# A change to a kernel

A Trainium2 kernel in Tile. Each change is traced through the code before it is run; then its result is given, and at the end why.

## The inputs

From the reference program:

~~~python
D_MODEL = 2048
BATCH = 1
SEQ = 256
DEPTH = 1
PLE_DIM = 256
MIX_W = D_MODEL
HGRN_W = MIX_W // 2
CONV_W = MIX_W - HGRN_W
HGRN_HEAD_DIM = 128
HGRN_HEADS = HGRN_W // HGRN_HEAD_DIM
HGRN_CHUNK = 64
CONV_K = 3
CONV_GROUPS = 8
D_FF = 5632
EPS = 1e-6
MIX_IN = 4 * HGRN_W + 3 * CONV_W
SPLITS = [HGRN_W, 2 * HGRN_W, 3 * HGRN_W, 4 * HGRN_W,
          4 * HGRN_W + CONV_W, 4 * HGRN_W + 2 * CONV_W]
kernel_name = "hymba_hgrn2_shortconv_macaron"
_first_inputs = setup_inputs
_narrow_inputs = setup_inputs
~~~

The reference program's inputs, by name, type and shape:

~~~text
x: float32 [1, 256, 2048]
p: float32 [1, 1, 256, 256]
norm_ffn1: float32 [1, 2048]
ffn1_gate: float32 [1, 2048, 5632]
ffn1_up: float32 [1, 2048, 5632]
ffn1_down: float32 [1, 5632, 2048]
norm_mix: float32 [1, 2048]
w_in: float32 [1, 2048, 7168]
conv_w: float32 [1, 3, 1024]
hgrn_lb_logits: float32 [2, 1024]
hgrn_norm: float32 [1, 128]
conv_norm: float32 [1, 1024]
w_out: float32 [1, 2048, 2048]
norm_ffn2: float32 [1, 2048]
ffn2_gate: float32 [1, 2048, 5632]
ffn2_up: float32 [1, 2048, 5632]
ffn2_down: float32 [1, 5632, 2048]
norm_ple: float32 [1, 2048]
w_ple: float32 [1, 256, 2048]
w_ple_gate: float32 [1, 2048, 2048]
norm_final: float32 [2048]
~~~

## The kernel

This version passes the check below.

~~~python
from contextlib import ExitStack
import concourse.bass as bass
import concourse.tile as tile
from concourse import mybir
from concourse._compat import with_exitstack
F32 = mybir.dt.float32
F32R = mybir.dt.float32r
I32 = mybir.dt.int32
AF = mybir.ActivationFunctionType
ALU = mybir.AluOpType
PSUM = bass.MemoryType.PSUM
P = 128
T = 256
T2 = 2 * T
NB = 16
NF = 44
NH = 8
EPS = 1e-6
MAGIC = float(0x5F3759DF)
STAGES = (2, 8, 32)
HW = 2 * NH
NM = 64 + 192 * len(STAGES)
C_FFN1, C_MIX, C_FFN2, C_PLE, C_FIN = 0, 16, 32, 48, 64
C_HN, C_CN, C_CW, C_LB, C_SEL, C_ID = 80, 81, 89, 113, 129, 139
NCST = C_ID + P
RAW_BUFS = 3
LOAD_AHEAD = 3
SPLIT_AHEAD = 2
class Step:
    def __init__(self, src, nk, mm, epi=None):
        self.src, self.nk, self.mm, self.epi = src, nk, mm, epi
        self.hooks = []
        self.before = self.after = None
@with_exitstack
def kernel_body(
    ctx: ExitStack, tc: tile.TileContext,
    xT, pT, cst_d, masks_d, w_first, w1g, w1u, w1d, w_in, w_i, w_out, w2g, w2u, w2d, w_pe, w_pg, out,
):
    nc = tc.nc
    V, A, TE = nc.vector, nc.scalar, nc.tensor
    const = ctx.enter_context(tc.tile_pool(name="const", bufs=1))
    wpool = ctx.enter_context(tc.tile_pool(name="wpool", bufs=4))
    tmp = ctx.enter_context(tc.tile_pool(name="tmp", bufs=2))
    psum = ctx.enter_context(tc.tile_pool(name="psum", bufs=8, space=PSUM))
    hT = const.tile([P, NB, T], F32, name="hT")
    xs = const.tile([P, NB, T2], F32R, name="xs")
    cst = const.tile([P, NCST], F32, name="cst")
    ones = const.tile([P, P], F32, name="ones")
    ones_r = const.tile([P, P], F32R, name="ones_r")
    sel = const.tile([P, 2 * P], F32R, name="sel")
    acc = const.tile([P, T], F32, name="acc")
    rb = const.tile([P, T], F32, name="rb")
    rt = const.tile([P, 2], F32, name="rt")
    lb = const.tile([P, NH], F32, name="lb")
    oml = const.tile([P, NH], F32, name="oml")
    ident = cst[:, C_ID:C_ID + P]
    def tt(shape=(P, T), dtype=F32, tag="t", bufs=6):
        return tmp.tile(list(shape), dtype, tag=tag, name=tag, bufs=bufs)
    def new_raw(s):
        s.raw = wpool.tile([P, NB, P], F32, tag="raw", name="raw", bufs=RAW_BUFS)
    def new_parts(s):
        s.half = s.nk // 2
        s.parts = [tuple(wpool.tile([P, NB // 2, P], F32R, tag=t, name=t) for t in ("hi", "lo"))
                   for _ in range(2)]
    def load_piece(s, a, b):
        nc.sync.dma_start(s.raw[:, a:b, :], s.src[:, a:b, :])
    def split_piece(s, a, b):
        hi, lo = s.parts[a // s.half]
        r, sl = s.raw[:, a:b, :], slice(a % s.half, a % s.half + b - a)
        A.activation(hi[:, sl, :], r, AF.Copy)
        V.tensor_tensor(lo[:, sl, :], r, hi[:, sl, :].bitcast(F32), ALU.subtract)
    def load(s, n=1):
        new_raw(s)
        for i in range(n):
            load_piece(s, i * s.nk // n, (i + 1) * s.nk // n)
    def split(s):
        new_parts(s)
        for k0 in (0, s.half):
            split_piece(s, k0, k0 + s.half)
    def product(hi, lo, m, ps, first, last):
        if not first:
            TE.matmul(ps[:, T:], lo, m[:, :T], start=False, stop=False)
        TE.matmul(ps, hi, m, start=first, stop=last)
        if first:
            TE.matmul(ps[:, T:], lo, m[:, :T], start=False, stop=False)
    def product_one(hi, lo, m, ps, first, last):
        TE.matmul(ps[:, :T], lo, m[:, :T], start=first, stop=False)
        TE.matmul(ps[:, :T], hi, m[:, T:], start=False, stop=False)
        TE.matmul(ps[:, :T], hi, m[:, :T], start=False, stop=last)
    def weights(s, k):
        hi, lo = s.parts[k // s.half]
        return hi[:, k % s.half, :], lo[:, k % s.half, :]
    def products(s, ps, rhs, start=True, stop=True, ks=None, one=False):
        ks = range(s.nk) if ks is None else ks
        f = product_one if one else product
        for i, k in enumerate(ks):
            f(*weights(s, k), rhs(k), ps, start and i == 0, stop and i == len(ks) - 1)
    def new_ps():
        return psum.tile([P, T2], F32, tag="ps", name="ps")
    def halves(ps):
        t = tt()
        A.activation(t, ps[:, T:], AF.Copy)
        V.tensor_tensor(t, ps[:, :T], t, ALU.add)
        return t
    def scaled(ps, dst=None):
        t = halves(ps)
        dst = t if dst is None else dst
        V.tensor_tensor(dst, t, rb, ALU.mult)
        return dst
    def sig(src):
        s = tt(tag="s", bufs=3)
        A.activation(s, src, AF.Sigmoid)
        return s
    def two(dst, src):
        A.activation(dst[:, :T], src, AF.Copy)
        V.tensor_tensor(dst[:, T:], src, dst[:, :T].bitcast(F32), ALU.subtract)
    def two_scaled(dst, src, col):
        A.activation(dst[:, :T], src, AF.Copy, scale=col)
        V.scalar_tensor_tensor(dst[:, T:], src, col, dst[:, :T].bitcast(F32), ALU.mult, ALU.subtract)
    def rsqrt(dst, v):
        V.tensor_scalar(dst.bitcast(I32), v.bitcast(I32), -0.5, MAGIC, ALU.mult, ALU.add)
        for _ in range(3):
            t = tt(shape=dst.shape)
            V.scalar_tensor_tensor(t, v, -0.5, dst, ALU.mult, ALU.mult)
            V.tensor_tensor(t, t, dst, ALU.mult)
            V.scalar_tensor_tensor(dst, t, 1.5, dst, ALU.add, ALU.mult)
    def square_sum(j):
        if j == 0:
            A.activation(acc, hT[:, 0, :], AF.Square)
        else:
            t = tt()
            A.activation(t, hT[:, j, :], AF.Square)
            V.tensor_tensor(acc, acc, t, ALU.add)
    def prep(j, c_gain):
        two_scaled(xs[:, j, :], hT[:, j, :], cst[:, c_gain + j:c_gain + j + 1])
    def row_scale():
        ps = new_ps()
        TE.matmul(ps[:, :T], ones, acc, start=True, stop=True)
        v = tt()
        V.tensor_scalar(v, ps[:, :T], 1.0 / (NB * P), EPS, ALU.mult, ALU.add)
        rsqrt(rb, v)
    def token_sum(ps, src, i, first, last):
        TE.matmul(ps[i][:, 0:1], src[:, i * P:(i + 1) * P], ones[:, 0:1], start=first, stop=last)
    def token_scale(ps):
        v = tt(shape=(P, 2), tag="v2", bufs=1)
        for i in range(2):
            V.tensor_scalar(v[:, i:i + 1], ps[i][:, 0:1], 1.0 / (NB * P), EPS, ALU.mult, ALU.add)
        rsqrt(rt, v)
    def residual(ps, j, c, c_gain, one=False):
        if one:
            V.scalar_tensor_tensor(hT[:, j, :], ps[:, :T], c, hT[:, j, :], ALU.mult, ALU.add)
            prep(j, c_gain)
            square_sum(j)
            return
        t = tt()
        A.activation(t, ps[:, T:], AF.Copy, scale=c)
        V.tensor_tensor(t, hT[:, j, :], t, ALU.add)
        V.scalar_tensor_tensor(hT[:, j, :], ps[:, :T], c, t, ALU.mult, ALU.add)
        prep(j, c_gain)
        square_sum(j)
    steps = []
    def at(i, f):
        steps[i].hooks.append(f)
    def add(*a, **k):
        steps.append(Step(*a, **k))
        return len(steps) - 1
    st = {}
    def gemm_in(epi, one=False):
        def mm(s):
            s.ps = new_ps()
            products(s, s.ps, lambda k: xs[:, k, :], one=one)
        return mm, (lambda s: epi(s.ps))
    def ffn(wg, wu, wd, c_next):
        def g_epi(ps):
            g = scaled(ps)
            s = sig(g)
            V.tensor_tensor(g, g, s, ALU.mult)
            st["g"] = g
        def u_epi(f):
            def epi(ps):
                u = scaled(ps)
                V.tensor_tensor(u, u, st["g"], ALU.mult)
                two(st["hid"][:, f, :], u)
            return epi
        i0 = len(steps)
        for f in range(NF):
            add(wg[f], NB, *gemm_in(g_epi))
            add(wu[f], NB, *gemm_in(u_epi(f)))
        def open_hid(s):
            st["pool"] = ExitStack()
            pool = st["pool"].enter_context(tc.tile_pool(name="hidp", bufs=1))
            st["hid"] = pool.tile([P, NF, T2], F32R, name="hid")
        def close_hid(s):
            st["pool"].close()
        steps[i0].before = open_hid
        for j in range(NB):
            for ci, (k0, n) in enumerate(((0, 16), (16, 16), (32, 12))):
                def mm(s, ci=ci, k0=k0, j=j):
                    if ci == 0:
                        st["d"] = new_ps()
                    products(s, st["d"], lambda k: st["hid"][:, k0 + k, :], start=ci == 0, stop=ci == 2,
                             one=j == NB - 1)
                epi = (lambda s, j=j: residual(st["d"], j, 0.5, c_next, j == NB - 1)) if ci == 2 else None
                add(wd[j][:, k0:k0 + n, :], n, mm, epi)
        steps[-1].after = close_hid
        return i0
    def mixer():
        i0 = len(steps)
        m = {}
        def open_mix(s):
            st["pool"] = ExitStack()
            m1 = st["pool"].enter_context(tc.tile_pool(name="mix1", bufs=1))
            m["Y"] = m1.tile([P, NH, T], F32, name="Y")
            m["Q"] = m1.tile([P, NH, T], F32, name="Q")
            m["masks"] = m1.tile([P, NM], F32, name="masks")
            m["m1"] = m1
            m["ub"] = [m1.tile([P, T + 2], F32, name=f"ub{i}") for i in range(2)]
            nc.sync.dma_start(m["masks"], masks_d)
            for u in m["ub"]:
                nc.gpsimd.memset(u[:, 0:2], 0.0)
            st["hg"] = ExitStack()
            m2 = st["hg"].enter_context(tc.tile_pool(name="mix2", bufs=1))
            m["K"] = m2.tile([P, NH, T], F32, name="K")
            m["f"] = m2.tile([P, NH * T], F32, name="f")
            m["t12"] = m2.tile([P, NH * T // 8], F32, name="t12")
            m["tot"] = [m2.tile([P, NH * T // n], F32, name=f"tot{n}") for n in (*STAGES, P)]
            m["V"] = m2.tile([P, 2, NH, P], F32, name="V")
            m["S"] = m2.tile([P, NH, 3, P], F32, name="S")
            m["M"] = m2.tile([P, HW, 192], F32, name="M")
            nc.gpsimd.memset(m["S"], 0.0)
        def close_hgrn():
            st["hg"].close()
            st["outp"] = ExitStack()
            m3 = st["outp"].enter_context(tc.tile_pool(name="mix3", bufs=1))
            m["out"] = m3.tile([P, NB, T2], F32R, name="mixout")
        def i_mm(kc):
            def mm(s):
                if kc == 0:
                    st["iv"] = new_ps(), new_ps()
                for k in range(4):
                    hi, lo = (t[:, 4 * (k % 2):4 * (k % 2) + 4, :].rearrange("p a c -> p (a c)")
                              for t in s.parts[k // 2])
                    for w, ps in enumerate(st["iv"]):
                        x = xs[:, 4 * kc + k, :]
                        x_hi, x_lo = x[:, w * P:(w + 1) * P], x[:, T + w * P:T + (w + 1) * P]
                        TE.matmul(ps, x_lo, hi, start=kc == 0 and k == 0, stop=False)
                        TE.matmul(ps, x_hi, lo, start=False, stop=False)
                        TE.matmul(ps, x_hi, hi, start=False, stop=kc == 3 and k == 3)
            return mm
        def i_epi(h0):
            for w, ps in enumerate(st["iv"]):
                A.activation(m["V"][:, w, h0:h0 + 4, :].rearrange("p h v -> p (h v)"), ps, AF.Copy,
                             scale=rt[:, w:w + 1])
        def q_of(h):
            return m["M"][:, 2 * h:2 * h + 2, :P]
        def windows(a):
            return a.rearrange("p (w t) -> p w t", w=2)
        def q_epi(h):
            def epi(ps):
                z = scaled(ps)
                V.tensor_tensor(q_of(h), windows(z), windows(sig(z)), ALU.mult)
            return epi
        def f_epi(h):
            def epi(ps):
                z = scaled(ps)
                s = sig(z)
                f = m["f"][:, h * T:(h + 1) * T]
                V.tensor_scalar(f, s, oml[:, h:h + 1], lb[:, h:h + 1], ALU.mult, ALU.add)
                A.activation(m["K"][:, h, :], f, AF.Copy, scale=-1.0, bias=1.0)
                V.tensor_tensor(windows(m["Q"][:, h, :]), q_of(h), windows(f), ALU.mult)
            return epi
        def pairs(a):
            return a.rearrange("p (b two) -> p b two", two=2)
        def base_moving():
            q = pairs(m["Q"].rearrange("p h t -> p (h t)"))
            A.activation(m["M"][:, :, P:], q[:, :, 1].rearrange("p (w b) -> p w b", w=HW), AF.Copy)
        def base_scores(h):
            ps = new_ps().rearrange("p (w t) -> p w t", w=2)
            for w in range(2):
                TE.matmul(ps[:, w, :192], m["K"][:, h, w * P:(w + 1) * P], m["M"][:, 2 * h + w, :],
                          start=True, stop=True)
            V.copy_predicated(m["S"][:, h, 0::2, :],
                              ident.bitcast(I32).unsqueeze(1).broadcast_to([P, 2, P]), ps[:, :, :P])
            V.copy_predicated(m["S"][:, h, 0::2, 1::2],
                              m["masks"][:, :64].bitcast(I32).unsqueeze(1).broadcast_to([P, 2, 64]),
                              ps[:, :, P:192])
        def base_update():
            f = pairs(m["f"])
            q = pairs(m["Q"].rearrange("p h t -> p (h t)"))
            k = pairs(m["K"].rearrange("p h t -> p (h t)"))
            V.tensor_tensor(q[:, :, 1], q[:, :, 1], f[:, :, 0], ALU.mult)
            V.tensor_tensor(m["tot"][0], f[:, :, 0], f[:, :, 1], ALU.mult)
            V.tensor_tensor(k[:, :, 0], k[:, :, 0], f[:, :, 1], ALU.mult)
        def fours(a, L):
            return a.rearrange("p h t -> p (h t)").rearrange("p (b j l) -> p b j l", j=4, l=L)
        def stage_moving(si):
            L = STAGES[si]
            n, nb = NH * T // (4 * L), P // (4 * L)
            t = m["tot"][si].rearrange("p (b j) -> p b j", j=4)
            t12 = m["t12"][:, :n]
            q = m["Q"].rearrange("p h (w t) -> p (h w) t", w=2).rearrange("p w (b j l) -> p w b j l", j=4, l=L)
            M = m["M"]
            A.activation(M[:, :, :96].rearrange("p w (b l) -> p w b l", b=nb),
                         q[:, :, :, 1:4, :].rearrange("p w b j l -> p w b (j l)"), AF.Copy)
            V.tensor_tensor(t12, t[:, :, 1], t[:, :, 2], ALU.mult)
            V.tensor_tensor(M[:, :, 160:].rearrange("p w (b l) -> p w b l", b=nb), q[:, :, :, 3, :],
                            t12.rearrange("p (w b) -> p w b", w=HW).unsqueeze(3).broadcast_to([P, HW, nb, L]),
                            ALU.mult)
            d2 = M[:, :, 96:160].rearrange("p w (b j l) -> p w b j l", b=nb, j=2)
            tw = m["tot"][si].rearrange("p (w b j) -> p w b j", w=HW, j=4)
            for j in range(2):
                V.tensor_tensor(d2[:, :, :, j, :], q[:, :, :, 2 + j, :],
                                tw[:, :, :, 1 + j:2 + j].broadcast_to([P, HW, nb, L]), ALU.mult)
        def stage_factors(si):
            n = NH * T // (4 * STAGES[si])
            t = m["tot"][si].rearrange("p (b j) -> p b j", j=4)
            t12 = m["t12"][:, :n]
            F = m["f"][:, :6 * n].rearrange("p (b j) -> p b j", j=6)
            A.activation(F[:, :, 0::5], t[:, :, 0::3], AF.Copy)
            V.tensor_tensor(F[:, :, 1::3], t[:, :, 0::2], t[:, :, 1::2], ALU.mult)
            V.tensor_tensor(F[:, :, 2:4], t[:, :, 0::3], t12.unsqueeze(2).broadcast_to([P, n, 2]), ALU.mult)
            V.tensor_tensor(m["tot"][si + 1], F[:, :, 1], F[:, :, 4], ALU.mult)
        def stage_scores(si, h):
            L = STAGES[si]
            nb = P // (4 * L)
            ps = new_ps().rearrange("p (w t) -> p w t", w=2)
            for w in range(2):
                TE.matmul(ps[:, w, :192], m["K"][:, h, w * P:(w + 1) * P], m["M"][:, 2 * h + w, :],
                          start=True, stop=True)
            c = 0
            for d in (1, 2, 3):
                n = 32 * (4 - d)
                dst = m["S"][:, h, 0::2, :].rearrange("p w (b l) -> p w b l", b=nb)[:, :, :, d * L:]
                msk = m["masks"][:, 64 + 192 * si + c:64 + 192 * si + c + n].bitcast(I32)
                V.copy_predicated(
                    dst, msk.rearrange("p (b l) -> p b l", b=nb).unsqueeze(1).broadcast_to([P, 2, nb, n // nb]),
                    ps[:, :, c:c + n].rearrange("p w (b l) -> p w b l", b=nb))
                c += n
        def stage_update(si, which):
            L = STAGES[si]
            n = NH * T // (4 * L)
            F = m["f"][:, :6 * n].rearrange("p (b j) -> p b j", j=6)
            a = fours(m[which], L)
            a = a[:, :, 1:4, :] if which == "Q" else a[:, :, 0:3, :]
            F = F[:, :, 0:3] if which == "Q" else F[:, :, 3:6]
            V.tensor_tensor(a, a, F.unsqueeze(3).broadcast_to([P, n, 3, L]), ALU.mult)
        def cross():
            for h0 in range(0, NH, 4):
                ps = new_ps().rearrange("p (h t) -> p h t", h=4)
                for h in range(4):
                    TE.matmul(ps[:, h, :], m["K"][:, h0 + h, :P], m["Q"][:, h0 + h, P:],
                              start=True, stop=True)
                A.activation(m["S"][:, h0:h0 + 4, 1, :], ps, AF.Copy)
        def pv(h0):
            ps = new_ps().rearrange("p (h t) -> p h t", h=2)
            for i in range(2):
                h = h0 + i
                TE.matmul(ps[:, i, :], m["V"][:, 0, h, :], m["S"][:, h, 0:2, :], start=True, stop=False)
                TE.matmul(ps[:, i, P:], m["V"][:, 1, h, :], m["S"][:, h, 2, :], start=False, stop=True)
            A.activation(m["Q"][:, h0:h0 + 2, :], ps, AF.Copy)
        def sq_parts(src):
            sq = tt()
            A.activation(sq, src, AF.Square)
            d = m["m1"].tile([P, T2], F32R, tag="sq", name="sq", bufs=2)
            two(d, sq)
            return d
        def stat(key, g, d, first, last):
            if first:
                st[key] = new_ps()
            e = sel[:, P - g:2 * P - g]
            TE.matmul(st[key][:, :T], e, d[:, :T], start=first, stop=False)
            TE.matmul(st[key][:, :T], e, d[:, T:], start=False, stop=last)
        def stat_done(key):
            v = tt()
            V.tensor_scalar(v, st[key][:, :T], 1.0 / P, EPS, ALU.mult, ALU.add)
            r = tt()
            rsqrt(r, v)
            rs = st["rs", key] = m["m1"].tile([P, T], F32R, tag="rs", name="rs", bufs=2)
            A.activation(rs, r, AF.Copy)
            V.tensor_scalar(r, r, cst[:, C_SEL + 9:C_SEL + 10], None, ALU.mult)
            V.scalar_tensor_tensor(rs, rs.bitcast(F32), cst[:, C_SEL + 8:C_SEL + 9], r, ALU.mult, ALU.add)
        def norm_rows(key, g):
            d = m["m1"].tile([P, T], F32R, tag="nr", name="nr", bufs=4)
            A.activation(d, st["rs", key].bitcast(F32), AF.Copy, scale=cst[:, C_SEL + g:C_SEL + g + 1])
            st["nr" + key, g] = d
        def norm(key, g, t):
            ps = new_ps()
            TE.matmul(ps[:, :T], ones_r, st["nr" + key, g], start=True, stop=True)
            V.tensor_tensor(t, ps[:, :T], t, ALU.mult)
        def c_epi(ps):
            st["c"] = scaled(ps)
        def v_epi(c):
            def epi(ps):
                u = m["ub"][c % 2]
                t = halves(ps)
                V.tensor_tensor(t, t, st["c"], ALU.mult)
                V.tensor_tensor(u[:, 2:], t, rb, ALU.mult)
                y = m["Y"][:, c, :]
                w = [cst[:, C_CW + j * NH + c:C_CW + j * NH + c + 1] for j in range(3)]
                V.tensor_scalar(y, u[:, 0:T], w[0], None, ALU.mult)
                V.scalar_tensor_tensor(y, u[:, 1:T + 1], w[1], y, ALU.mult, ALU.add)
                V.scalar_tensor_tensor(y, u[:, 2:T + 2], w[2], y, ALU.mult, ALU.add)
            return epi
        def b_epi(c):
            def epi(ps):
                t = scaled(ps)
                y = m["Y"][:, c, :]
                V.tensor_tensor(y, y, t, ALU.mult)
                st["sqy", c] = sq_parts(y)
            return epi
        def g_epi(h):
            def epi(ps):
                z = scaled(ps)
                s = sig(z)
                V.scalar_tensor_tensor(z, z, cst[:, C_HN:C_HN + 1], s, ALU.mult, ALU.mult)
                V.tensor_tensor(z, z, m["Q"][:, h, :], ALU.mult)
                two(m["out"][:, h, :], z)
            return epi
        for h0 in (0, 4):
            for kc in range(4):
                add(w_i[h0 + kc], NB, i_mm(kc), (lambda s, h0=h0: i_epi(h0)) if kc == 3 else None)
        for h in range(NH):
            add(w_in[h], NB, *gemm_in(q_epi(h)))
            add(w_in[NH + h], NB, *gemm_in(f_epi(h)))
        c0 = len(steps)
        for c in range(NH):
            add(w_in[5 * NH + c], NB, *gemm_in(c_epi))
            add(w_in[6 * NH + c], NB, *gemm_in(v_epi(c)))
            add(w_in[4 * NH + c], NB, *gemm_in(b_epi(c)))
        g0 = len(steps)
        for h in range(NH):
            add(w_in[3 * NH + h], NB, *gemm_in(g_epi(h)))
        steps[i0].before = open_mix
        def rt_hook():
            ps = new_ps(), new_ps()
            for i in range(2):
                token_sum(ps, acc, i, True, True)
            token_scale(ps)
        at(i0, rt_hook)
        at(c0, base_moving)
        for h in range(NH):
            at(c0 + 1 + h // 4, lambda h=h: base_scores(h))
        at(c0 + 2, base_update)
        k = c0 + 3
        for si in range(len(STAGES)):
            at(k, lambda si=si: stage_moving(si))
            if si:
                at(k, lambda si=si: stage_update(si - 1, "K"))
            at(k, lambda si=si: stage_factors(si))
            for h in range(NH):
                at(k + 1 + h // 4, lambda si=si, h=h: stage_scores(si, h))
            at(k + 1, lambda si=si: stage_update(si, "Q"))
            k += 3
        at(k - 1, lambda: stage_update(len(STAGES) - 1, "K"))
        at(k, cross)
        for h0 in range(0, NH, 2):
            def pv2(h0=h0):
                pv(h0)
                for h in (h0, h0 + 1):
                    st["sqo", h] = sq_parts(m["Q"][:, h, :])
            def stats2(h0=h0):
                for h in (h0, h0 + 1):
                    stat("o", h, st["sqo", h], h == 0, h == NH - 1)
            at(k + 1 + h0 // 2, pv2)
            at(k + 3 + h0 // 2, stats2)
        k += 6
        at(k, close_hgrn)
        at(k, lambda: stat_done("o"))
        for h in range(NH):
            at(k + 2 + h // 2, lambda h=h: norm_rows("o", h))
            at(k + 3 + h // 2, lambda h=h: norm("o", h, m["Q"][:, h, :]))
        assert k + 3 < g0
        def conv_out(key, c):
            y = m["Y"][:, c, :]
            norm(key, c, y)
            two_scaled(m["out"][:, NH + c, :], y, cst[:, C_CN + c:C_CN + c + 1])
        for c in range(NH):
            key = "y0" if c < 4 else "y1"
            at(c0 + 3 * c + 4, lambda c=c, key=key: stat(key, c, st["sqy", c], c % 4 == 0, c % 4 == 3))
            if c < 4:
                at(k + 1 + c, lambda c=c: norm_rows("y0", c))
                at(k + 2 + c, lambda c=c: conv_out("y0", c))
            else:
                at(g0 + 3 + c // 6, lambda c=c: norm_rows("y1", c))
                at(g0 + 4 + c // 6, lambda c=c: conv_out("y1", c))
        at(k - 2, lambda: stat_done("y0"))
        at(g0 + 1, lambda: stat_done("y1"))
        order = [*range(8, 16), *range(8)]
        for j in range(NB):
            def mm(s, j=j):
                s.ps = new_ps()
                products(s, s.ps, lambda k: m["out"][:, k, :], ks=order, one=j == NB - 1)
            add(w_out[j], NB, mm, lambda s, j=j: residual(s.ps, j, 1.0, C_FFN2, j == NB - 1))
        def close_mix(s):
            st["outp"].close()
            st["pool"].close()
        steps[-1].after = close_mix
        return i0
    def ple():
        i0 = len(steps)
        m = st["ple"] = {}
        def open_ple(s):
            st["pool"] = ExitStack()
            p1 = m["pool"] = st["pool"].enter_context(tc.tile_pool(name="ple1", bufs=1))
            m["p"] = p1.tile([P, 2, T], F32, name="p")
            m["px"] = p1.tile([P, 2, T2], F32R, name="px")
            m["w"] = p1.tile([P, NB, 2 * P], F32, name="wpe")
            m["pe"] = p1.tile([P, NB, T], F32, name="pe")
            m["hg"] = p1.tile([P, NB, T], F32, name="hg")
            nc.sync.dma_start(m["p"], pT)
            for j in (0, 8):
                nc.sync.dma_start(m["w"][:, j:j + 8, :], w_pe[:, j:j + 8, :])
        def p_parts():
            for k in range(2):
                two(m["px"][:, k, :], m["p"][:, k, :])
        def pe_parts(j):
            hi = m["pool"].tile([P, 2, 2 * P], F32R, tag="pwh", name="pwh", bufs=2)
            lo = m["pool"].tile([P, 2, 2 * P], F32R, tag="pwl", name="pwl", bufs=2)
            w = m["w"][:, j:j + 2, :]
            A.activation(hi, w, AF.Copy)
            V.tensor_tensor(lo, w, hi.bitcast(F32), ALU.subtract)
            st["pw", j] = hi, lo
        def pe_mm(j):
            hi, lo = st["pw", j - j % 2]
            ps = new_ps()
            for k in range(2):
                sl = slice(k * P, (k + 1) * P)
                product(hi[:, j % 2, sl], lo[:, j % 2, sl], m["px"][:, k, :], ps, k == 0, k == 1)
            t = tt()
            A.activation(t, ps[:, T:], AF.Copy)
            V.tensor_tensor(m["pe"][:, j, :], ps[:, :T], t, ALU.add)
        def gate_epi(j):
            def epi(ps):
                s = st["s", j] = m["pool"].tile([P, T], F32, tag="sg", name="sg", bufs=4)
                if j < NB - 1:
                    A.activation(s, scaled(ps), AF.Sigmoid)
                    return
                token_sums_first()
                z, sq, h, pe = tt(), tt(), hT[:, j, :], m["pe"][:, j, :]
                for i in range(2):
                    a = slice(i * P, (i + 1) * P)
                    V.tensor_tensor(z[:, a], ps[:, a], rb[:, a], ALU.mult)
                    A.activation(s[:, a], z[:, a], AF.Sigmoid)
                for i in range(2):
                    a = slice(i * P, (i + 1) * P)
                    V.tensor_tensor(s[:, a], s[:, a], pe[:, a], ALU.mult)
                    V.tensor_tensor(h[:, a], h[:, a], s[:, a], ALU.add)
                    A.activation(sq[:, a], h[:, a], AF.Square)
                    token_sum(st["ts"], sq, i, False, True)
                A.activation(m["hg"][:, j, :], h, AF.Copy, scale=cst[:, C_FIN + j:C_FIN + j + 1])
            return epi
        def token_sums_first():
            st["ts"] = new_ps(), new_ps()
            for i in range(2):
                token_sum(st["ts"], acc, i, True, False)
        def gated(j):
            s, h = st["s", j], hT[:, j, :]
            V.tensor_tensor(s, s, m["pe"][:, j, :], ALU.mult)
            V.tensor_tensor(h, h, s, ALU.add)
            square_sum(j)
            A.activation(m["hg"][:, j, :], h, AF.Copy, scale=cst[:, C_FIN + j:C_FIN + j + 1])
        for j in range(NB):
            add(w_pg[j], NB, *gemm_in(gate_epi(j), one=j == NB - 1))
        at(i0, p_parts)
        for j in range(0, NB, 2):
            at(i0 + 1 + j // 2, lambda j=j: pe_parts(j))
            for d in range(2):
                at(i0 + 2 + j // 2, lambda j=j + d: pe_mm(j))
        for j in range(NB - 1):
            at(i0 + max(j, 2 + j // 2), lambda j=j: gated(j))
        steps[i0].before = open_ple
        return i0
    i_f1 = ffn(w1g, w1u, w1d, C_MIX)
    i_mix = mixer()
    i_f2 = ffn(w2g, w2u, w2d, C_PLE)
    i_ple = ple()
    scale_at = {i_f1 + 4, i_mix, i_f2, i_ple}
    late = []
    nc.sync.dma_start(cst, cst_d)
    for i in range(2):
        steps[i].src = w_first[i]
        new_raw(steps[i])
        new_parts(steps[i])
    pieces = [(k, k + 2) for k in range(0, NB, 2)]
    for a, b in pieces:
        nc.sync.dma_start(hT[:, a:b, :], xT[:, a:b, :])
        load_piece(steps[a // 8], 2 * (a % 8), 2 * (a % 8) + 4)
    load(steps[2], 2)
    V.memset(ones, 1.0)
    A.activation(ones_r, ones, AF.Copy)
    selz = tt(shape=(P, T))
    V.memset(selz, 0.0)
    V.memset(selz[:, P:P + 1], 1.0)
    V.memset(selz[:, P + NH:P + NH + 1], 1.0)
    A.activation(sel, selz, AF.Copy)
    for i in range(2):
        steps[i].ps = new_ps()
    with tc.manual_schedule():
        for a, b in pieces:
            s = steps[a // 8]
            for j in range(a, b):
                prep(j, C_FFN1)
            split_piece(s, 2 * (a % 8), 2 * (a % 8) + 4)
            for k in range(a, b):
                for i in range(2):
                    product(*weights(s, 2 * (k % 8) + i), xs[:, k, :], steps[i].ps, k == 0, k == NB - 1)
        split(steps[2])
        load(steps[3])
        split(steps[3])
        sums = acc, rb
        for j in range(NB):
            sq = sums[j] if j < 2 else tt()
            A.activation(sq, hT[:, j, :], AF.Square)
            if j >= 2:
                V.tensor_tensor(sums[j % 2], sums[j % 2], sq, ALU.add)
        V.tensor_tensor(acc, acc, rb, ALU.add)
    def prologue():
        mx, e0, e1 = (tt(shape=(P, NH), tag="lbt", bufs=3) for _ in range(3))
        l0, l1 = cst[:, C_LB:C_LB + NH], cst[:, C_LB + NH:C_LB + 2 * NH]
        V.tensor_tensor(mx, l0, l1, ALU.max)
        V.tensor_tensor(e0, l0, mx, ALU.subtract)
        V.tensor_tensor(e1, l1, mx, ALU.subtract)
        A.activation(e0, e0, AF.Exp)
        A.activation(e1, e1, AF.Exp)
        V.tensor_tensor(e1, e0, e1, ALU.add)
        V.reciprocal(e1, e1)
        V.tensor_tensor(lb, e0, e1, ALU.mult)
        V.tensor_scalar(oml, lb, -1.0, 1.0, ALU.mult, ALU.add)
    n = len(steps)
    for i, s in enumerate(steps):
        if 0 < i < n - LOAD_AHEAD:
            load(steps[i + LOAD_AHEAD])
        if 1 < i < n - SPLIT_AHEAD:
            split(steps[i + SPLIT_AHEAD])
        if s.before:
            s.before(s)
        if i > 1:
            s.mm(s)
        if i == 0:
            prologue()
        if i in scale_at:
            row_scale()
            while late:
                late.pop(0)()
        if i < 4:
            late.append(lambda s=s: s.epi(s))
        elif s.epi:
            s.epi(s)
        for f in s.hooks:
            f()
        if s.after:
            s.after(s)
    m = st["ple"]
    ps = st["ts"]
    token_scale(ps)
    dg = tt()
    for i in range(2):
        V.tensor_scalar(dg[:, i * P:(i + 1) * P], ident, rt[:, i:i + 1], None, ALU.mult)
    ps = new_ps()
    TE.matmul(ps[:, :T], ones, dg, start=True, stop=True)
    for a, b in ((0, 1), (1, 3), (3, 6), (6, 9), (9, 12), (12, 16)):
        o = m["hg"][:, a:b, :]
        V.tensor_tensor(o, o, ps[:, :T].unsqueeze(1).broadcast_to([P, b - a, T]), ALU.mult)
        nc.sync.dma_start(out[:, a:b, :], o)
    st["pool"].close()
def kernel(**inputs):
    import numpy as np
    import concourse.bacc as bacc
    from concourse.bass_utils import run_bass_kernel_spmd
    a = {k: np.asarray(v) for k, v in inputs.items()}
    def cols(w):
        k, n = w.shape
        return np.ascontiguousarray(w.reshape(k // P, P, n // P, P).transpose(2, 1, 0, 3))
    def vec(v):
        return v.reshape(-1, P).T
    s = np.arange(P)
    masks = [s[:, None] == 2 * np.arange(64)[None, :]]
    for L in STAGES:
        for d in (1, 2, 3):
            t = s[s % (4 * L) >= d * L]
            masks.append((s // L)[:, None] == (t // L - d)[None, :])
    masks = np.concatenate(masks, 1).astype(np.float32)
    row, g = np.arange(P)[:, None], np.arange(NH)[None, :]
    pick = np.concatenate([(row == g) | (row == NH + g), row < NH, row >= NH], 1).astype(np.float32)
    pick[:, NH] -= pick[:, NH + 1]
    cst = np.concatenate(
        [vec(a["norm_ffn1"][0]), vec(a["norm_mix"][0]), vec(a["norm_ffn2"][0]), vec(a["norm_ple"][0]),
         vec(a["norm_final"]), vec(a["hgrn_norm"][0]), vec(a["conv_norm"][0]),
         vec(a["conv_w"][0].reshape(-1)), vec(a["hgrn_lb_logits"].reshape(-1)), pick,
         np.eye(P, dtype=np.float32)], axis=1)
    w_pe = cols(a["w_ple"][0]).reshape(NB, P, 2 * P).transpose(1, 0, 2)
    w_first = np.stack([a[k][0][:, :P].reshape(2, 8, P, P) for k in ("ffn1_gate", "ffn1_up")], 3)
    w_first = w_first.transpose(0, 2, 1, 3, 4).reshape(2, P, NB, P)
    w_i = a["w_in"][0][:, 2 * NH * P:3 * NH * P].reshape(4, 4, P, 2, 4 * P).transpose(3, 0, 2, 1, 4)
    arrays = {
        "xT": a["x"][0].T.reshape(NB, P, T).transpose(1, 0, 2),
        "pT": a["p"][0, 0].T.reshape(2, P, T).transpose(1, 0, 2),
        "cst": cst, "masks": masks,
        "w_first": w_first,
        "w1g": cols(a["ffn1_gate"][0]), "w1u": cols(a["ffn1_up"][0]), "w1d": cols(a["ffn1_down"][0]),
        "w_in": cols(a["w_in"][0]), "w_i": w_i.reshape(8, P, NB, P), "w_out": cols(a["w_out"][0]),
        "w2g": cols(a["ffn2_gate"][0]), "w2u": cols(a["ffn2_up"][0]), "w2d": cols(a["ffn2_down"][0]),
        "w_pe": w_pe, "w_pg": cols(a["w_ple_gate"][0]),
    }
    arrays = {k: np.ascontiguousarray(v) for k, v in arrays.items()}
    nc = bacc.Bacc("TRN2", target_bir_lowering=False, num_devices=1)
    args = [nc.dram_tensor(k, v.shape, mybir.dt.from_np(v.dtype), kind="ExternalInput").ap()
            for k, v in arrays.items()]
    args.append(nc.dram_tensor("out_0_dram", (P, NB, T), F32, kind="ExternalOutput").ap())
    with tile.TileContext(nc) as tc:
        kernel_body(tc, *args)
    r = run_bass_kernel_spmd(nc, [arrays], core_ids=[0])
    got = r.results[0]["out_0_dram"]
    return np.ascontiguousarray(got.transpose(1, 0, 2).reshape(NB * P, T).T).reshape(1, T, NB * P)
~~~

## The check

Each version is built for the chip and then run in the instruction-level simulator with its race detector on. The run must end, and the outputs must be finite and agree with the reference within bounds. A version can fail by a data race, a semaphore race, a deadlock, NaN or inf, wrong values, a read of memory that it has not written, or a refusal by the build. The simulator fills memory that was never written with NaN and refuses most reads of bytes that still belong to an earlier tile. Tile gives a tile its slot at its first write; tiles of one tag take their slots in the order in which the code first writes them, while other ready work may be reordered; a deadlock over slots is found when the kernel is built.

## Change 1, to the kernel above

~~~diff
--- before.py
+++ after.py
@@ -23,6 +23,9 @@
 C_FFN1, C_MIX, C_FFN2, C_PLE, C_FIN = 0, 16, 32, 48, 64
 C_HN, C_CN, C_CW, C_LB, C_SEL, C_ID = 80, 81, 89, 113, 129, 139
 NCST = C_ID + P
+CHUNKS = ((8, 0), (12, 4), (12, 4), (12, 4))
+NS = 4
+NK2 = NB // 2
 RAW_BUFS = 3
 LOAD_AHEAD = 3
 SPLIT_AHEAD = 2
@@ -30,11 +33,11 @@
     def __init__(self, src, nk, mm, epi=None):
         self.src, self.nk, self.mm, self.epi = src, nk, mm, epi
         self.hooks = []
-        self.before = self.after = None
+        self.before = self.after = self.ld = self.sp = None
 @with_exitstack
 def kernel_body(
     ctx: ExitStack, tc: tile.TileContext,
-    xT, pT, cst_d, masks_d, w_first, w1g, w1u, w1d, w_in, w_i, w_out, w2g, w2u, w2d, w_pe, w_pg, out,
+    xT, pT, cst_d, masks_d, w_first, w1g, w1u, w1s, w1d, w_in, w_i, w_out, w2g, w2u, w2s, w2d, w_pe, w_pg, out,
 ):
     nc = tc.nc
     V, A, TE = nc.vector, nc.scalar, nc.tensor
@@ -42,6 +45,7 @@
     wpool = ctx.enter_context(tc.tile_pool(name="wpool", bufs=4))
     tmp = ctx.enter_context(tc.tile_pool(name="tmp", bufs=2))
     psum = ctx.enter_context(tc.tile_pool(name="psum", bufs=8, space=PSUM))
+    dram = ctx.enter_context(tc.tile_pool(name="dram", bufs=1, space=bass.MemoryType.DRAM))
     hT = const.tile([P, NB, T], F32, name="hT")
     xs = const.tile([P, NB, T2], F32R, name="xs")
     cst = const.tile([P, NCST], F32, name="cst")
@@ -51,6 +55,7 @@
     acc = const.tile([P, T], F32, name="acc")
     rb = const.tile([P, T], F32, name="rb")
     rt = const.tile([P, 2], F32, name="rt")
+    rho = const.tile([P, P], F32, name="rho")
     lb = const.tile([P, NH], F32, name="lb")
     oml = const.tile([P, NH], F32, name="oml")
     ident = cst[:, C_ID:C_ID + P]
@@ -59,9 +64,9 @@
     def new_raw(s):
         s.raw = wpool.tile([P, NB, P], F32, tag="raw", name="raw", bufs=RAW_BUFS)
     def new_parts(s):
-        s.half = s.nk // 2
+        s.half = s.nk // 2 if s.nk > 8 else s.nk
         s.parts = [tuple(wpool.tile([P, NB // 2, P], F32R, tag=t, name=t) for t in ("hi", "lo"))
-                   for _ in range(2)]
+                   for _ in range(s.nk // s.half)]
     def load_piece(s, a, b):
         nc.sync.dma_start(s.raw[:, a:b, :], s.src[:, a:b, :])
     def split_piece(s, a, b):
@@ -70,12 +75,18 @@
         A.activation(hi[:, sl, :], r, AF.Copy)
         V.tensor_tensor(lo[:, sl, :], r, hi[:, sl, :].bitcast(F32), ALU.subtract)
     def load(s, n=1):
+        if s.ld:
+            return s.ld(s)
+        if s.src is None:
+            return
         new_raw(s)
         for i in range(n):
             load_piece(s, i * s.nk // n, (i + 1) * s.nk // n)
     def split(s):
+        if s.sp:
+            return s.sp(s)
         new_parts(s)
-        for k0 in (0, s.half):
+        for k0 in range(0, s.nk, s.half):
             split_piece(s, k0, k0 + s.half)
     def product(hi, lo, m, ps, first, last):
         if not first:
@@ -146,16 +157,18 @@
         for i in range(2):
             V.tensor_scalar(v[:, i:i + 1], ps[i][:, 0:1], 1.0 / (NB * P), EPS, ALU.mult, ALU.add)
         rsqrt(rt, v)
+    def partial(ps, j, c):
+        t = tt()
+        A.activation(t, ps[:, T:], AF.Copy, scale=c)
+        V.tensor_tensor(t, hT[:, j, :], t, ALU.add)
+        V.scalar_tensor_tensor(hT[:, j, :], ps[:, :T], c, t, ALU.mult, ALU.add)
     def residual(ps, j, c, c_gain, one=False):
         if one:
             V.scalar_tensor_tensor(hT[:, j, :], ps[:, :T], c, hT[:, j, :], ALU.mult, ALU.add)
             prep(j, c_gain)
             square_sum(j)
             return
-        t = tt()
-        A.activation(t, ps[:, T:], AF.Copy, scale=c)
-        V.tensor_tensor(t, hT[:, j, :], t, ALU.add)
-        V.scalar_tensor_tensor(hT[:, j, :], ps[:, :T], c, t, ALU.mult, ALU.add)
+        partial(ps, j, c)
         prep(j, c_gain)
         square_sum(j)
     steps = []
@@ -170,38 +183,182 @@
             s.ps = new_ps()
             products(s, s.ps, lambda k: xs[:, k, :], one=one)
         return mm, (lambda s: epi(s.ps))
-    def ffn(wg, wu, wd, c_next):
+    FA, FB = ("P1", "P2", "P6"), ("P5", "P3", "P7", "P4")
+    FORMS = {"P4": 0, "P5": 1, "P6": 2, "P7": 3, "P3": 4}
+    def rows():
+        ps = new_ps(), new_ps()
+        for i in range(2):
+            token_sum(ps, acc, i, True, True)
+        token_scale(ps)
+        V.reciprocal(rho, rb[:, :P])
+        V.tensor_tensor(rho, rb[:, P:], rho, ALU.mult)
+    def forms(kp, c_gain, sd):
+        pool = st["spool"]
+        a = pool.tile([P, 5, P], F32, tag="ec", name="fa", bufs=2)
+        f = pool.tile([P, 5, P], F32, tag="ey", name="ff", bufs=2)
+        x = pool.tile([P, 2, 5, P], F32R, tag="xf", name="xf", bufs=2)
+        for i in range(2):
+            j = 2 * kp + i
+            A.activation(a[:, 2 * i:2 * i + 2, :].rearrange("p a t -> p (a t)"), hT[:, j, :], AF.Copy,
+                         scale=cst[:, c_gain + j:c_gain + j + 1])
+        a11, a21, a12 = a[:, 0, :], a[:, 1, :], a[:, 2, :]
+        V.tensor_tensor(a21, a21, rho, ALU.mult)
+        V.tensor_tensor(f[:, 0, :], a[:, 3, :], rho, ALU.mult)
+        V.tensor_tensor(f[:, 1, :], a21, f[:, 0, :], ALU.subtract)
+        V.tensor_tensor(f[:, 2, :], f[:, 1, :], a11, ALU.subtract)
+        V.tensor_tensor(f[:, 3, :], a11, a21, ALU.subtract)
+        V.tensor_tensor(f[:, 4, :], a12, f[:, 2, :], ALU.add)
+        A.activation(x[:, 0], f, AF.Copy)
+        V.tensor_tensor(x[:, 1], f, x[:, 0].bitcast(F32), ALU.subtract)
+        nc.gpsimd.dma_start(sd[:, kp, :], x.rearrange("p a f t -> p (a f t)").bitcast(F32))
+    def seven(ws, sd, finish):
+        res, g = [], {}
+        def stationary(kp, p):
+            if p in ("P1", "P2"):
+                x = xs[:, 2 * kp + (p == "P2"), :]
+                return x[:, :P], x[:, T:T + P]
+            i = FORMS[p]
+            x = g["xf", kp].bitcast(F32R)
+            return x[:, i * P:(i + 1) * P], x[:, (5 + i) * P:(6 + i) * P]
+        def mm(kp, names, key):
+            def f(s):
+                if kp == 0 and key == "a":
+                    for p in (*FA, *FB):
+                        g[p] = new_ps()
+                hi, lo = g[key, kp]
+                for i, p in enumerate(names):
+                    x_hi, x_lo = stationary(kp, p)
+                    TE.matmul(g[p], x_lo, hi[:, i, :], start=kp == 0, stop=False)
+                    TE.matmul(g[p], x_hi, hi[:, i, :], start=False, stop=False)
+                    TE.matmul(g[p], x_hi, lo[:, i, :], start=False, stop=kp == NK2 - 1)
+            return f
+        def ld(kp):
+            def f(s):
+                pool = st["spool"]
+                r = g["raw", kp] = pool.tile([P, 4, T2], F32, tag="sraw", name="sraw", bufs=1)
+                nc.sync.dma_start(r, ws[kp])
+                x = g["xf", kp] = pool.tile([P, 10 * P], F32, tag="xf", name="xf", bufs=2)
+                nc.sync.dma_start(x, sd[:, kp, :])
+            return f
+        def pieces(hi, lo, todo):
+            for sl, src in todo:
+                A.activation(hi[:, sl, :], src, AF.Copy)
+                V.tensor_tensor(lo[:, sl, :], src, hi[:, sl, :].bitcast(F32), ALU.subtract)
+        def sp_a(kp):
+            def f(s):
+                pool, r = st["spool"], g["raw", kp]
+                t = g["t", kp] = pool.tile([P, 3, T2], F32, tag="st", name="st", bufs=1)
+                hi, lo = g["a", kp] = tuple(pool.tile([P, 3, T2], F32R, tag="a" + n, name="a" + n, bufs=1)
+                                            for n in ("hi", "lo"))
+                pieces(hi, lo, [(slice(0, 2), r[:, 0:2, :])])
+                V.tensor_tensor(t[:, 0:2, :], r[:, 0:3:2, :], r[:, 3:4, :].broadcast_to([P, 2, T2]), ALU.add)
+                V.tensor_tensor(t[:, 2, :], t[:, 0, :], r[:, 2, :], ALU.add)
+                V.tensor_tensor(r[:, 3, :], t[:, 2, :], r[:, 1, :], ALU.add)
+                pieces(hi, lo, [(2, t[:, 2, :])])
+            return f
+        def sp_b(kp):
+            def f(s):
+                pool, r, t = st["spool"], g["raw", kp], g["t", kp]
+                hi, lo = g["b", kp] = tuple(pool.tile([P, 4, T2], F32R, tag="b" + n, name="b" + n, bufs=1)
+                                            for n in ("hi", "lo"))
+                pieces(hi, lo, [(slice(0, 3, 2), t[:, 0:2, :]), (slice(1, 4, 2), r[:, 2:4, :])])
+            return f
+        def epi(s):
+            pool = st["spool"]
+            def e(tag, bufs=2):
+                return pool.tile([P, 5 * P], F32, tag=tag, name=tag, bufs=bufs)[:, :T2]
+            def silu_mul(c, u):
+                y = e("ey")
+                A.activation(y, c, AF.Sigmoid, scale=rt[:, 0:1])
+                V.scalar_tensor_tensor(c, c, rt[:, 0:1], y, ALU.mult, ALU.mult)
+                V.scalar_tensor_tensor(c, u, rt[:, 0:1], c, ALU.mult, ALU.mult)
+            a, c0, v = e("ea", 1), e("ec"), e("ey")
+            A.activation(a, g["P1"], AF.Copy)
+            V.tensor_tensor(c0, g["P2"], a, ALU.add)
+            V.tensor_tensor(a, g["P6"], a, ALU.add)
+            V.tensor_tensor(v, g["P5"], a, ALU.subtract)
+            V.tensor_tensor(v, g["P3"], v, ALU.add)
+            silu_mul(c0, v)
+            V.tensor_tensor(a, g["P7"], a, ALU.add)
+            c1 = e("ec")
+            V.tensor_tensor(c1, g["P4"], a, ALU.add)
+            V.tensor_tensor(a, g["P5"], a, ALU.subtract)
+            silu_mul(c1, a)
+            finish(c0, c1)
+        for kp in range(NK2):
+            for key, names, sp in (("a", FA, sp_a), ("b", FB, sp_b)):
+                s = Step(None, 0, mm(kp, names, key), epi if key == "b" and kp == NK2 - 1 else None)
+                s.sp = sp(kp)
+                s.ld = ld(kp) if key == "a" else None
+                res.append(s)
+        return res
+    def ffn(wg, wu, wsd, wd, c_gain, c_next, name):
+        sd = dram.tile([P, NK2, 10 * P], F32, name="forms" + name)
         def g_epi(ps):
             g = scaled(ps)
             s = sig(g)
             V.tensor_tensor(g, g, s, ALU.mult)
             st["g"] = g
-        def u_epi(f):
+        def u_epi(k):
             def epi(ps):
                 u = scaled(ps)
                 V.tensor_tensor(u, u, st["g"], ALU.mult)
-                two(st["hid"][:, f, :], u)
+                two(st["hid"][:, k, :], u)
             return epi
+        def turn(k0, c):
+            for k in range(0, NS, 2):
+                ps = new_ps()
+                for i in range(2):
+                    for w in range(2):
+                        o = i * T + w * P
+                        TE.transpose(ps[:, o:o + P], c[w][:, (k + i) * P:(k + i + 1) * P], ident)
+                d = st["hid"][:, k0 + k:k0 + k + 2, :]
+                p = ps.rearrange("p (k t) -> p k t", k=2)
+                A.activation(d[:, :, :T], p, AF.Copy)
+                V.tensor_tensor(d[:, :, T:], p, d[:, :, :T].bitcast(F32), ALU.subtract)
         i0 = len(steps)
-        for f in range(NF):
-            add(wg[f], NB, *gemm_in(g_epi))
-            add(wu[f], NB, *gemm_in(u_epi(f)))
+        f0 = ng = 0
+        for ci, (nf, ns) in enumerate(CHUNKS):
+            last = ci == len(CHUNKS) - 1
+            std = []
+            for k in range(ns, nf):
+                std.append(Step(wg[f0 + k], NB, *gemm_in(g_epi)))
+                std.append(Step(wu[f0 + k], NB, *gemm_in(u_epi(k))))
+            if ns:
+                got = []
+                h = seven(wsd[ng], sd, lambda *c, got=got: got.extend(c))
+                ng += 1
+                seq, std = [*h[:2]], std
+                for x in h[2:]:
+                    seq += [std.pop(0), x]
+                seq += std
+                seq[-1].hooks.append(lambda got=got: turn(0, got))
+                steps.extend(seq)
+            else:
+                steps.extend(std)
+            order = [*range(ns, nf), *range(ns)]
+            for j in range(NB):
+                one = last and j == NB - 1
+                def mm(s, j=j, order=order, one=one):
+                    s.ps = new_ps()
+                    products(s, s.ps, lambda k: st["hid"][:, k, :], ks=order, one=one)
+                def epi(s, j=j, last=last, one=one):
+                    if last:
+                        residual(s.ps, j, 0.5, c_next, one)
+                    else:
+                        partial(s.ps, j, 0.5)
+                add(wd[j][:, f0:f0 + nf, :], nf, mm, epi)
+            f0 += nf
+        at(i0 + 5, rows)
+        for kp in range(NK2):
+            at(i0 + 6 + kp, lambda kp=kp: forms(kp, c_gain, sd))
         def open_hid(s):
             st["pool"] = ExitStack()
-            pool = st["pool"].enter_context(tc.tile_pool(name="hidp", bufs=1))
-            st["hid"] = pool.tile([P, NF, T2], F32R, name="hid")
+            pool = st["spool"] = st["pool"].enter_context(tc.tile_pool(name="hidp", bufs=1))
+            st["hid"] = pool.tile([P, max(n for n, _ in CHUNKS), T2], F32R, name="hid")
         def close_hid(s):
             st["pool"].close()
         steps[i0].before = open_hid
-        for j in range(NB):
-            for ci, (k0, n) in enumerate(((0, 16), (16, 16), (32, 12))):
-                def mm(s, ci=ci, k0=k0, j=j):
-                    if ci == 0:
-                        st["d"] = new_ps()
-                    products(s, st["d"], lambda k: st["hid"][:, k0 + k, :], start=ci == 0, stop=ci == 2,
-                             one=j == NB - 1)
-                epi = (lambda s, j=j: residual(st["d"], j, 0.5, c_next, j == NB - 1)) if ci == 2 else None
-                add(wd[j][:, k0:k0 + n, :], n, mm, epi)
         steps[-1].after = close_hid
         return i0
     def mixer():
@@ -570,9 +727,9 @@
             at(i0 + max(j, 2 + j // 2), lambda j=j: gated(j))
         steps[i0].before = open_ple
         return i0
-    i_f1 = ffn(w1g, w1u, w1d, C_MIX)
+    i_f1 = ffn(w1g, w1u, w1s, w1d, C_FFN1, C_MIX, "1")
     i_mix = mixer()
-    i_f2 = ffn(w2g, w2u, w2d, C_PLE)
+    i_f2 = ffn(w2g, w2u, w2s, w2d, C_FFN2, C_PLE, "2")
     i_ple = ple()
     scale_at = {i_f1 + 4, i_mix, i_f2, i_ple}
     late = []
@@ -688,6 +845,14 @@
          vec(a["norm_final"]), vec(a["hgrn_norm"][0]), vec(a["conv_norm"][0]),
          vec(a["conv_w"][0].reshape(-1)), vec(a["hgrn_lb_logits"].reshape(-1)), pick,
          np.eye(P, dtype=np.float32)], axis=1)
+    def sevens(gate, up):
+        res, f0 = [], 0
+        for nf, ns in CHUNKS:
+            if ns:
+                g, u = (w[:, f0 * P:(f0 + NS) * P].reshape(NK2, 2, P, NS * P) for w in (gate, up))
+                res.append(np.stack([g[:, 0], g[:, 1], u[:, 1], u[:, 0]], 2))
+            f0 += nf
+        return np.stack(res)
     w_pe = cols(a["w_ple"][0]).reshape(NB, P, 2 * P).transpose(1, 0, 2)
     w_first = np.stack([a[k][0][:, :P].reshape(2, 8, P, P) for k in ("ffn1_gate", "ffn1_up")], 3)
     w_first = w_first.transpose(0, 2, 1, 3, 4).reshape(2, P, NB, P)
@@ -697,9 +862,9 @@
         "pT": a["p"][0, 0].T.reshape(2, P, T).transpose(1, 0, 2),
         "cst": cst, "masks": masks,
         "w_first": w_first,
-        "w1g": cols(a["ffn1_gate"][0]), "w1u": cols(a["ffn1_up"][0]), "w1d": cols(a["ffn1_down"][0]),
+        "w1g": cols(a["ffn1_gate"][0]), "w1u": cols(a["ffn1_up"][0]), "w1s": sevens(a["ffn1_gate"][0], a["ffn1_up"][0]), "w1d": cols(a["ffn1_down"][0]),
         "w_in": cols(a["w_in"][0]), "w_i": w_i.reshape(8, P, NB, P), "w_out": cols(a["w_out"][0]),
-        "w2g": cols(a["ffn2_gate"][0]), "w2u": cols(a["ffn2_up"][0]), "w2d": cols(a["ffn2_down"][0]),
+        "w2g": cols(a["ffn2_gate"][0]), "w2u": cols(a["ffn2_up"][0]), "w2s": sevens(a["ffn2_gate"][0], a["ffn2_up"][0]), "w2d": cols(a["ffn2_down"][0]),
         "w_pe": w_pe, "w_pg": cols(a["w_ple_gate"][0]),
     }
     arrays = {k: np.ascontiguousarray(v) for k, v in arrays.items()}
~~~

### Trace

1. Hunks in order.
- Constants: `CHUNKS` sums to 8+12+12+12 = 44 = NF; `NS` = 4, `NK2` = 8.
- `Step` gains `ld` and `sp`.
- The signature gains `w1s` and `w2s`.
- New DRAM pool and tile `rho` [P,P].
- `new_parts`, `load`, `split` handle nk ≤ 8 and the custom steps.
- `partial` is factored out of `residual`.
- `rows`, `forms`, `seven` are new: tags ec, ey, ea, xf, sraw, st, ahi/alo, bhi/blo, and seven PSUM tiles of tag ps.
- `ffn` is chunked, with `hid` of 12 blocks and `turn`.
- Host: `sevens` builds [3,8,P,4,512].

2. Argument order. `arrays` inserts w1s between w1u and w1d, and w2s likewise; the signature has the same order. `wsd[ng]` takes ng 0..2 and `ws[kp]` is [P,4,512], matching `r` [P,4,T2].

3. Part tiles. nk=16 gives half 8 and two parts, as before for `w_first`. nk=8 gives half 8 and one part: k=7 uses parts[0], index 7. nk=12 gives half 6: k=11 uses parts[1], index 5. `range(0, s.nk, s.half)` covers each. b steps have src None, so `load` returns; `split` takes `s.sp`.

4. Is the seven-product algebra right? Blocks: A11 and A21 are the token halves of hT[2kp], A12 and A22 those of hT[2kp+1]. r0=B11 (gate even), r1=B21 (gate odd), r2=B22 (up odd), r3=B12 (up even). Then t0=B11+B12, t1=B22+B12, t2=t0+B22, new r3=t2+B21. f0=A22, f1=A21−A22, f2=f1−A11, f3=A11−A21, f4=A12+f2.
- c0 = P1+P2 = A11B11+A12B21.
- P5−P6−P1 = −(A21−A22)B22+A11B12+A11B22; adding P3=f4·B22 leaves A11B12+A12B22.
- P1+P6+P7 = A21B11−A22(B11+B12+B22); adding P4 gives A21B11+A22B21.
- P5 minus the same sum gives A21B12+A22B22.

All four blocks are right.

5. Do the operand indices match? FA pairs P1, P2, P6 with hi[0..2] = r0, r1, t2. FB is P5, P3, P7, P4; `slice(0, 3, 2)` receives t0 and t1, `slice(1, 4, 2)` receives r2 and new r3. FORMS gives P4:f0, P5:f1, P6:f2, P7:f3, P3:f4. The stored layout "a f t" puts hi at i*P and lo at (5+i)*P, as `stationary` slices it.

6. Scaling. Second-half rows carry rho = rb2/rb1, with the token on the free axis. Outputs have tokens on partitions, and `rt[:, 0:1]` is the first half's scale. Row t of c1 gets rb2/rb1·rb1 = rb2. `silu_mul` applies rt to gate and to up. `rows` hangs on i0+5, after `row_scale` (i0+4 in the first FFN, i0 in the second). acc stays unchanged until `square_sum` in the last chunk.

7. Could forms see an altered hT? They run at i0+6..i0+13. Chunk 0 has 16 gate/up steps, so the first `partial` is at i0+16. `xs` is rewritten only by `prep` in `residual`, in the last chunk's down steps, after its seven-product steps. Both inputs hold.

8. PSUM slots. At a0 of a group (step q) seven tiles are named, then written in a0 and b0; one of eight remains. Sequence: q a0, q+1 b0, q+2 std, q+3 a1, q+4 std, q+5 b1, ..., q+28 std, q+29 b7, q+30 and q+31 std. Each standard step holds one tile and its epilogue releases it before the next standard matmul. b7's epilogue empties the seven; `turn` follows at q+31. No hook in this span asks for a second tile. The passing code also holds a stat tile across more than eight others, so slots come from a free set.

9. SBUF slots with one buffer.
- sraw(1) load at q: readers sp_a(0) at q−2, sp_b(0) at q−1.
- General: load for k+1 at a_k+1, sp_b(k) at a_k.
- ahi(1) written at q+1, after mm a0 at q. bhi(1) at q+3, after mm b0 at q+1.
- st(1) at q+1, after sp_b(0) at q−1.
- xf(2) at q+4 needs b0, q+1. Last: xf(7) at a7−3 needs b5, nine steps before b7.
- ec: c0 and c1 fill both slots until `turn`. ey: v and the first y; the second y takes the first y's place.

Every wait points to earlier work; no cycle is found.

10. Is the DRAM exchange ordered? `nc.gpsimd.dma_start(sd[:, kp, :], ...)` writes and `nc.sync.dma_start(x, sd[:, kp, :])` reads, on different queues. The Trainium skill's "DMA: Bandwidth & Descriptors" says only the completion semaphore orders two DMAs. `sd` is a pool tile, so Tile tracks the write-read pair and supplies that wait. Forms end at i0+13 and the first load is at i0+29. forms1 and forms2 are separate tiles.

11. Dtypes. The DMA store uses `.bitcast(F32)`, the load is F32 to F32: no cast. The matmul reads `.bitcast(F32R)` of bytes that ScalarE and VectorE wrote as F32R before the round trip. Whether the builder demands a directly rounded producer is not stated by the Trainium skill; the values themselves are rounded. Every VectorE operation in `epi` has one PSUM input. The GpSimd DMA touches only SBUF and DRAM.

12. `turn`. Four fp32 transposes fill columns i*256+w*128 of one bank; "PSUM — Partial Sum Buffer" says clearing touches bits, not data, so earlier quarters survive. `p` is [P,2,256]; ScalarE writes the hi half and VectorE the lo. Blocks 0..3 are features f0..f0+3, as `sevens` slices them; standard steps fill 4..11; `wd[j][:, f0:f0+nf, :]` with `order` agrees.

13. Down sums. `partial` adds 0.5 of each chunk to hT; the last chunk adds, preps and squares. Only its j=15 uses `one`, with the matching residual.

14. Space in the FFN, bytes per partition.
- hidp: hid 24576, sraw 8192, xf 10240, st 6144, ahi/alo 12288, bhi/blo 16384, ec 5120, ey 5120, ea 2560 = 90624 (before: 90112).
- const: 49152 + 1068 + 512 + 512 + 1024 + 1024 + 1024 + 8 + 512 + 64 = 54900.
- wpool: 24576 + 32768 = 57344. tmp: 6144 + 3072 + 8 + 96 = 9320.

Total 212188; rounding cst, rt and v2 to 32 adds 68, giving 212256. About 212,800 bytes can be used, so about 550 bytes stay free. The mixer's 86912 is smaller than hidp.

15. Weighing. The algebra, indices, slots and lifetimes close. The riskiest new access is the F32R stationary operand read back through DRAM, closed for order by the tracked tile `sd` and for values by `x` being written as F32R. The remaining doubts are the builder's view of that bitcast and the narrow space margin. The forecast is a pass.

Verdict before the run: it passes the check (chance of passing: 80 in 100).

### Result

The version passed the check. It also gave the right result on a Trainium2 chip.

## Why change 1 passed

A near version deadlocked:

~~~text
DeadlockException: Deadlock detected!
Tile ps_8755 (needed by I-8756, InstMatmult from kernel.py::491) is waiting for a slot of tag 'b1' of pool 'psum' (bufs=1); all of that tag's slots are held by ps_8567.
Tile hi_9133 (needed by I-9137, InstActivation from kernel.py::75) is waiting for a slot of tag 'hi' (without tag= or offset=, a tile's tag is its name) of pool 'wpool' (bufs=4); all of that tag's slots are held by hi_8918, hi_8920, hi_9074, hi_9076.
[cut]
~~~

From that version to this one (the hunks that bear on the fault; 4 others are left out):

~~~diff
--- before.py
+++ after.py
@@ -45,5 +45,5 @@
     wpool = ctx.enter_context(tc.tile_pool(name="wpool", bufs=4))
     tmp = ctx.enter_context(tc.tile_pool(name="tmp", bufs=2))
-    psum = ctx.enter_context(tc.tile_pool(name="psum", bufs=1, space=PSUM))
+    psum = ctx.enter_context(tc.tile_pool(name="psum", bufs=8, space=PSUM))
     dram = ctx.enter_context(tc.tile_pool(name="dram", bufs=1, space=bass.MemoryType.DRAM))
     hT = const.tile([P, NB, T], F32, name="hT")
@@ -107,10 +107,6 @@
         for i, k in enumerate(ks):
             f(*weights(s, k), rhs(k), ps, start and i == 0, stop and i == len(ks) - 1)
-    banks = {"free": list(range(8)), "n": 0}
-    def bank(b):
-        return psum.tile([P, T2], F32, tag=f"b{b}", name="ps", bufs=1)
     def new_ps():
-        banks["n"] += 1
-        return bank(banks["free"][banks["n"] % len(banks["free"])])
+        return psum.tile([P, T2], F32, tag="ps", name="ps")
     def halves(ps):
         t = tt()
~~~

The easiest thing to break was the supply of PSUM slots. `seven` keeps seven accumulators live from a0 to b7 between ordinary matmuls, and the mixer's `stat` tiles also stay live over many steps. `psum.tile([P, T2], F32, tag="ps", name="ps")` with `bufs=8` lets a new tile take whichever slot is free. With seven held, each ordinary step uses the eighth, and its epilogue releases it before the next.

The near version tied each tile to one bank: `tag=f"b{b}"`, `bufs=1`, chosen by `banks["n"] % len(banks["free"])`. Nothing in the printed lines checks whether the chosen bank's last tile has been released; whether the hunks left out change the list `banks["free"]` is not shown. The message shows ps_8755 waiting for tag 'b1', whose only slot ps_8567 holds.

The holder is likely a `stat` accumulator. "y0" opens at c0+4 and closes at c0+13, with nine gemm tiles plus score tiles between, so an eight-bank rotation returns to its bank while matmuls into it are still to come. The message does not name that function. The wait for 'hi' is likely a consequence: split tiles are held for matmuls that cannot proceed.

The deciding rule, that a tile waits for a slot of its own tag, comes from the message. The original kernel also had the shared tag with eight slots.

The trace in hindsight. The forecast was right. Step 8 decided it: it counted seven held tiles plus one, and noted the long-lived stat tile that the near version appears to trip over.

Step 9 is false in "nine steps before b7": b5 is q+21 and b7 is q+29, eight steps; the xf(7) load at q+24 still follows b5.

Step 11 is false in "Every VectorE operation in `epi` has one PSUM input": the two in `silu_mul` have none; none has two, so it stays legal.

The build settles step 11's guess about the F32R bitcast after the DRAM round trip, and step 14's narrow space margin. The chip run also gave the right result.

To carry over. When long-lived PSUM accumulators are mixed with short ones, check whether each new tile can take any free slot or is tied to one bank by its tag. With a fixed rotation, count the tiles requested while each accumulator stays open.
